# Rework of the first expert's row gathering (slot read plus one-hot products), with PE filler transposes, a Sqrt table preload and delayed weight loads

A Trainium2 kernel in raw Bass, reviewed for correctness before it was run.

## The reference

~~~python
import math
import jax, jax.numpy as jnp
from jax import lax
import numpy as np
D_MODEL = 1024
BATCH = 1
SEQ = 512
DEPTH = 1
DEC_BATCH = 1
DEC_SEQ = 64
PAST_LEN = 512
CHUNK = 64
Q_BLOCK = 128
EPS = 1e-6
R_HEADS = 4
R_DK = 128
R_DV = 2 * R_DK
ROPE_BASE = 10000.0
D_HEADS = 4
D_DH = 128
D_DV = 2 * D_DH
R_QK_W = R_HEADS * R_DK
R_V_W = R_HEADS * R_DV
D_QK_W = D_HEADS * 2 * D_DH
D_V_W = D_HEADS * D_DV
SPLITS = (R_QK_W, R_QK_W, R_V_W, R_V_W, D_QK_W, D_QK_W, D_V_W, D_MODEL, D_MODEL)
SPLIT_POINTS = tuple(int(s) for s in np.cumsum(SPLITS)[:-1])
IN_W = int(sum(SPLITS))
N_GROUPS = 4
EXP_PER_GROUP = 4
N_EXPERTS = N_GROUPS * EXP_PER_GROUP
TOP_K = 2
D_FF = 512
kernel_name = "hybrid_retention_diffattn_hmoe_stream_step"
F32 = jnp.float32
def rmsnorm(x, g):
    xf = x.astype(F32)
    y = xf * lax.rsqrt(jnp.mean(xf * xf, axis=-1, keepdims=True) + EPS)
    return (y * g.astype(F32)).astype(x.dtype)
def retention_log_gamma():
    return jnp.log1p(-jnp.exp2(-5.0 - jnp.arange(R_HEADS, dtype=F32)))
def rotary(x, pos):
    half = x.shape[-1] // 2
    inv = 1.0 / (ROPE_BASE ** jnp.linspace(0.0, 1.0, half, dtype=F32))
    ang = pos.astype(F32)[:, None] * inv[None, :]
    cos = jnp.cos(ang)[None, :, None, :]
    sin = jnp.sin(ang)[None, :, None, :]
    x1, x2 = x[..., :half], x[..., half:]
    return jnp.concatenate([x1 * cos - x2 * sin, x1 * sin + x2 * cos], axis=-1)
def project(h, w_in, pos, g_q, g_k):
    B, T, _ = h.shape
    z = jnp.einsum('btd,de->bte', h, w_in)
    rq, rk, rv, rg, dq, dk, dv, gr, gd = jnp.split(z, SPLIT_POINTS, axis=-1)
    rq = rotary(rq.reshape(B, T, R_HEADS, R_DK).astype(F32), pos)
    rk = rotary(rk.reshape(B, T, R_HEADS, R_DK).astype(F32), pos) * (R_DK ** -0.5)
    rv = rv.reshape(B, T, R_HEADS, R_DV).astype(F32)
    rq, rk, rv = (a.transpose(0, 2, 1, 3) for a in (rq, rk, rv))
    dq = rmsnorm(dq.reshape(B, T, D_HEADS, 2, D_DH), g_q)
    dk = rmsnorm(dk.reshape(B, T, D_HEADS, 2, D_DH), g_k)
    dv = dv.reshape(B, T, D_HEADS, D_DV)
    return rq, rk, rv, rg, dq, dk, dv, gr, gd
def retention_chunk(state, q, k, v, log_gamma):
    L = q.shape[2]
    idx = jnp.arange(L, dtype=F32)
    intra = jnp.exp(log_gamma[:, None, None] * jnp.abs(idx[:, None] - idx[None, :]))
    s = jnp.einsum('bhld,bhmd->bhlm', q, k) * intra[None]
    o = jnp.einsum('bhlm,bhmv->bhlv', s, v)
    inter = jnp.exp(log_gamma[:, None] * (idx[None, :] + 1.0))
    o = o + jnp.einsum('bhld,bhdv->bhlv', q, state) * inter[None, :, :, None]
    wk = jnp.exp(log_gamma[:, None] * (L - 1.0 - idx[None, :]))
    new_state = (state * jnp.exp(log_gamma * L)[None, :, None, None]
                 + jnp.einsum('bhld,bhlv->bhdv', k * wk[None, :, :, None], v))
    return new_state, o
def retention_prompt(q, k, v, log_gamma):
    B, H, T, _ = q.shape
    n_chunks = T // CHUNK
    def to_chunks(a):
        return a.reshape(B, H, n_chunks, CHUNK, a.shape[-1]).transpose(2, 0, 1, 3, 4)
    def step(s, qkv):
        qc, kc, vc = qkv
        return retention_chunk(s, qc, kc, vc, log_gamma)
    s0 = jnp.zeros((B, H, R_DK, R_DV), F32)
    s_fin, o = lax.scan(step, s0, (to_chunks(q), to_chunks(k), to_chunks(v)))
    o = o.transpose(1, 2, 0, 3, 4).reshape(B, H, T, R_DV)
    return o, s_fin
def retention_out(o, rg, g_ret, w_ret_o):
    B, H, T, _ = o.shape
    o = rmsnorm(o, g_ret).transpose(0, 2, 1, 3).reshape(B, T, R_V_W).astype(rg.dtype)
    return jnp.einsum('btv,vd->btd', jax.nn.silu(rg) * o, w_ret_o)
def diff_attend(q, k, v, lam, mask):
    s = jnp.einsum('bqhmd,bkhmd->bhmqk', q, k).astype(F32) * (D_DH ** -0.5)
    if mask is not None:
        s = jnp.where(mask[None, None, None], s, -jnp.inf)
    p = jax.nn.softmax(s, axis=-1)
    a = p[:, :, 0] - lam * p[:, :, 1]
    return jnp.einsum('bhqk,bkhv->bhqv', a, v.astype(F32))
def diff_attn_prompt(q, k, v, lam):
    B, T = q.shape[:2]
    n_blocks = T // Q_BLOCK
    qb = q.reshape(B, n_blocks, Q_BLOCK, D_HEADS, 2, D_DH).swapaxes(0, 1)
    key_chunk = jnp.arange(T) // CHUNK
    def block(args):
        qi, i = args
        q_chunk = (i * Q_BLOCK + jnp.arange(Q_BLOCK)) // CHUNK
        mask = key_chunk[None, :] <= q_chunk[:, None]
        return diff_attend(qi, k, v, lam, mask)
    o = lax.map(block, (qb, jnp.arange(n_blocks)))
    return o.transpose(1, 2, 0, 3, 4).reshape(B, D_HEADS, T, D_DV)
def diff_out(o, g_sub, lam_init, w_diff_o, dtype):
    B, H, T, _ = o.shape
    o = rmsnorm(o, g_sub) * (1.0 - lam_init)
    o = o.transpose(0, 2, 1, 3).reshape(B, T, D_V_W).astype(dtype)
    return jnp.einsum('btv,vd->btd', o, w_diff_o)
def gated_merge(x, y_r, y_d, gr, gd, w_out):
    m = jax.nn.sigmoid(gr) * y_r + jax.nn.sigmoid(gd) * y_d
    return x + jnp.einsum('btd,de->bte', m, w_out)
def hier_moe(h, w_group, b_group, w_expert, b_expert, w_gate, w_up, w_down):
    B, T, D = h.shape
    xt = h.reshape(B * T, D)
    xf = xt.astype(F32)
    g_logits = xf @ w_group.astype(F32) + b_group.astype(F32)
    g_prob = jax.nn.softmax(g_logits, axis=-1)
    g_idx = jnp.argmax(g_logits, axis=-1)
    g_w = jnp.take_along_axis(g_prob, g_idx[:, None], axis=-1)
    e_logits = (xf @ w_expert.astype(F32) + b_expert.astype(F32)).reshape(-1, N_GROUPS, EXP_PER_GROUP)
    e_sel = jnp.take_along_axis(e_logits, g_idx[:, None, None], axis=1)[:, 0]
    e_prob = jax.nn.softmax(e_sel, axis=-1)
    top_v, top_i = lax.top_k(e_prob, TOP_K)
    top_v = top_v / jnp.sum(top_v, axis=-1, keepdims=True)
    global_idx = g_idx[:, None] * EXP_PER_GROUP + top_i
    combine = jnp.sum(jax.nn.one_hot(global_idx, N_EXPERTS, dtype=F32) * (g_w * top_v)[..., None], axis=1)
    y = jnp.zeros((B * T, D), F32)
    for e in range(N_EXPERTS):
        he = jax.nn.silu(xt @ w_gate[e]) * (xt @ w_up[e])
        y = y + combine[:, e:e + 1] * (he @ w_down[e]).astype(F32)
    return y.reshape(B, T, D).astype(h.dtype)
def setup_inputs(seed: int = 0) -> dict:
    key = jax.random.key(seed)
    ks = jax.random.split(key, 32)
    nrm = lambda k, shape, scale: jax.random.normal(k, shape, F32) * scale
    gain = lambda k, shape: 1.0 + 0.02 * jax.random.normal(k, shape, F32)
    L = DEPTH
    return {
        "x_prompt": nrm(ks[0], (BATCH, SEQ, D_MODEL), 1.0),
        "x_sample": nrm(ks[1], (DEC_BATCH, DEC_SEQ, D_MODEL), 1.0),
        "cache_k": nrm(ks[2], (L, DEC_BATCH, PAST_LEN, D_HEADS, 2 * D_DH), 1.0),
        "cache_v": nrm(ks[3], (L, DEC_BATCH, PAST_LEN, D_HEADS, D_DV), 1.0),
        "state_ret": nrm(ks[4], (L, DEC_BATCH, R_HEADS, R_DK, R_DV), 1.0),
        "g_mix": gain(ks[5], (L, D_MODEL)),
        "w_in": nrm(ks[6], (L, D_MODEL, IN_W), D_MODEL ** -0.5),
        "g_q": gain(ks[7], (L, D_DH)),
        "g_k": gain(ks[8], (L, D_DH)),
        "lambda_q1": nrm(ks[9], (L, D_DH), 0.1),
        "lambda_k1": nrm(ks[10], (L, D_DH), 0.1),
        "lambda_q2": nrm(ks[11], (L, D_DH), 0.1),
        "lambda_k2": nrm(ks[12], (L, D_DH), 0.1),
        "g_ret": gain(ks[13], (L, R_DV)),
        "w_ret_o": nrm(ks[14], (L, R_V_W, D_MODEL), R_V_W ** -0.5),
        "g_sub": gain(ks[15], (L, D_DV)),
        "w_diff_o": nrm(ks[16], (L, D_V_W, D_MODEL), D_V_W ** -0.5),
        "w_out": nrm(ks[17], (L, D_MODEL, D_MODEL), D_MODEL ** -0.5),
        "g_ffn": gain(ks[18], (L, D_MODEL)),
        "w_group": nrm(ks[19], (L, D_MODEL, N_GROUPS), D_MODEL ** -0.5),
        "b_group": nrm(ks[20], (L, N_GROUPS), 0.01),
        "w_expert": nrm(ks[21], (L, D_MODEL, N_EXPERTS), D_MODEL ** -0.5),
        "b_expert": nrm(ks[22], (L, N_EXPERTS), 0.01),
        "w_gate": nrm(ks[23], (L, N_EXPERTS, D_MODEL, D_FF), D_MODEL ** -0.5),
        "w_up": nrm(ks[24], (L, N_EXPERTS, D_MODEL, D_FF), D_MODEL ** -0.5),
        "w_down": nrm(ks[25], (L, N_EXPERTS, D_FF, D_MODEL), D_FF ** -0.5),
    }
def reference(x_prompt, x_sample, cache_k, cache_v, state_ret, g_mix, w_in, g_q, g_k,
              lambda_q1, lambda_k1, lambda_q2, lambda_k2, g_ret, w_ret_o, g_sub, w_diff_o,
              w_out, g_ffn, w_group, b_group, w_expert, b_expert, w_gate, w_up, w_down):
    log_gamma = retention_log_gamma()
    xp, xs = x_prompt, x_sample
    Bp, Tp = xp.shape[:2]
    Bs, Ts = xs.shape[:2]
    pos_p = jnp.arange(Tp, dtype=jnp.int32)
    pos_s = PAST_LEN + jnp.arange(Ts, dtype=jnp.int32)
    kp_l, vp_l, sp_l, ks_l, vs_l, ss_l = [], [], [], [], [], []
    for l in range(DEPTH):
        lam_init = 0.8 - 0.6 * math.exp(-0.3 * l)
        lam = (jnp.exp(jnp.sum(lambda_q1[l].astype(F32) * lambda_k1[l].astype(F32)))
               - jnp.exp(jnp.sum(lambda_q2[l].astype(F32) * lambda_k2[l].astype(F32))) + lam_init)
        h = rmsnorm(xp, g_mix[l])
        rq, rk, rv, rg, dq, dk, dv, gr, gd = project(h, w_in[l], pos_p, g_q[l], g_k[l])
        o_r, s_fin = retention_prompt(rq, rk, rv, log_gamma)
        o_d = diff_attn_prompt(dq, dk, dv, lam)
        xp = gated_merge(xp, retention_out(o_r, rg, g_ret[l], w_ret_o[l]),
                         diff_out(o_d, g_sub[l], lam_init, w_diff_o[l], xp.dtype), gr, gd, w_out[l])
        xp = xp + hier_moe(rmsnorm(xp, g_ffn[l]), w_group[l], b_group[l], w_expert[l], b_expert[l],
                           w_gate[l], w_up[l], w_down[l])
        kp_l.append(dk.reshape(Bp, Tp, D_HEADS, 2 * D_DH).astype(x_prompt.dtype))
        vp_l.append(dv.astype(x_prompt.dtype))
        sp_l.append(s_fin.astype(x_prompt.dtype))
        h = rmsnorm(xs, g_mix[l])
        rq, rk, rv, rg, dq, dk, dv, gr, gd = project(h, w_in[l], pos_s, g_q[l], g_k[l])
        s_new, o_r = retention_chunk(state_ret[l].astype(F32), rq, rk, rv, log_gamma)
        k_all = jnp.concatenate([cache_k[l].reshape(Bs, -1, D_HEADS, 2, D_DH).astype(dk.dtype), dk], axis=1)
        v_all = jnp.concatenate([cache_v[l].astype(dv.dtype), dv], axis=1)
        o_d = diff_attend(dq, k_all, v_all, lam, None)
        xs = gated_merge(xs, retention_out(o_r, rg, g_ret[l], w_ret_o[l]),
                         diff_out(o_d, g_sub[l], lam_init, w_diff_o[l], xs.dtype), gr, gd, w_out[l])
        xs = xs + hier_moe(rmsnorm(xs, g_ffn[l]), w_group[l], b_group[l], w_expert[l], b_expert[l],
                           w_gate[l], w_up[l], w_down[l])
        ks_l.append(dk.reshape(Bs, Ts, D_HEADS, 2 * D_DH).astype(x_sample.dtype))
        vs_l.append(dv.astype(x_sample.dtype))
        ss_l.append(s_new.astype(x_sample.dtype))
    return (xp, xs, jnp.stack(kp_l), jnp.stack(vp_l), jnp.stack(sp_l),
            jnp.stack(ks_l), jnp.stack(vs_l), jnp.stack(ss_l))
_drawn_inputs = setup_inputs
def setup_inputs(seed=0):
    import zlib
    import numpy as np
    out = dict(_drawn_inputs(seed))
    spreads = {}
    factors = {'g_k': 2.703,
     'g_ret': 2.899,
     'g_sub': 7.526,
     'b_group': 18.273,
     'b_expert': 16.227,
     'g_ffn': 3.097}
    for name, (base, spread) in spreads.items():
        noise = np.random.default_rng([zlib.crc32(name.encode()), seed]).standard_normal(out[name].shape)
        drawn = base * np.exp(spread * noise) if base else spread * noise
        out[name] = __import__('jax').numpy.asarray(drawn.astype(out[name].dtype))
    for name, factor in factors.items():
        out[name] = (out[name] * factor).astype(out[name].dtype)
    return out
~~~

## The kernel before

This version passed the check below.

Parts that the change does not touch are left out, as marked.

~~~python
import math
import numpy as np
import concourse.bass as bass
from concourse import mybir
P = 128
D_MODEL = 1024
PROMPT = 512
SAMPLE = 64
PAST = 512
CHUNK = 64
TT = 5
PT = PROMPT // P
ROWS = TT * P
REAL = PROMPT + SAMPLE
EPS = 1e-6
H = 4
DK = 128
DV = 256
IN_W = 8192
KC = D_MODEL // P
COLS = 512
NE, NG, EPG = 16, 4, 4
NR = NG + NE
CAP = TT * P
XW = D_MODEL + 32
PAD = NE * CAP
ORDER = (0, PT, 1, 2, 3)
EXPERT = [EPG * (i % NG) + i // NG for i in range(NE)]
D_FF = 512
FK = D_FF // P
BLK = 2048
WR = 4
RAW, SPL = 12, 8
IN_CHUNKS = IN_W // COLS
OUT_CHUNKS = 3 * D_MODEL // COLS
CHUNKS = IN_CHUNKS + OUT_CHUNKS
PURE = 8
BPC = D_MODEL * COLS // P // BLK
N0 = CHUNKS * BPC
EB = 6
PASS_BLOCKS = EB * NE
UNITS = H * TT
KEYS = PROMPT + PAST + SAMPLE
SC = DK ** -0.5
NEG = -1e30
BLOCK = 32
STRIPS = P // BLOCK
TURNED = 16 * STRIPS * TT
LAM_INIT = 0.8 - 0.6 * math.exp(0.0)
SINK = ROWS
FILL_AT = 26
BY_PRODUCT = 3
FIRST_PARTS = ((0, 1), (1, 2), (2, 4), (4, 6), (6, 8))
SECTION = [("k", 4096, 0), ("k", 4608, 512), ("q", 3072, 0), ("q", 3584, 512), ("rq", 0, 0), ("rk", 512, 0),
           ("v", 5120, 0), ("v", 5632, 512), ("rv", 1024, 0), ("rv", 1536, 512), ("gd", 7168, 0), ("gd", 7680, 512),
           ("rg", 2048, 0), ("rg", 2560, 512), ("gr", 6144, 0), ("gr", 6656, 512)]
NORMED = [c for c, (kind, _, _) in enumerate(SECTION) if kind in ("k", "q")]
DVE_CHUNKS = [c for c, (kind, _, _) in enumerate(SECTION) if kind in ("k", "q", "rq", "rk")]
GAMMA = [1.0 - 2.0 ** (-5.0 - h) for h in range(H)]
def shape_constants():
    f = np.float32
    p = np.arange(P)
    tok = np.arange(ROWS).reshape(TT, P).T
    e = np.arange(NE)
    gen = np.concatenate([np.eye(P), (p[:, None] < p[None, :]), np.ones((P, P)), tok,
                          np.tile(CAP * e, (P, 1)), np.tile(NE - e, (P, 1)),
                          PAD + P * (e // EPG % 2) + p[:, None]], axis=1).astype(f)
    empty = np.zeros((2, P, XW), f)
    empty[:, :, D_MODEL] = SINK + np.arange(2 * P).reshape(2, P)
    inv = (f(1.0) / (f(10000.0) ** np.linspace(0.0, 1.0, DK // 2, dtype=f))).astype(f)
    ang = (tok.astype(f)[:, :, None] * inv[None, None, :]).astype(f).astype(np.float64)
# ... lines 72 to 85 left out
    count = np.tile(1 + p, (P, 1)).astype(f)
    return {"c_gen": gen, "c_count": count, "c_rot": rot.reshape(P, -1), "c_ret": ret, "c_empty": empty}
class Steps:
    def __init__(self, eng, sem):
# ... lines 90 to 94 left out
def build(nc, a, o):
    f32, f32r, u32, i32 = mybir.dt.float32, mybir.dt.float32r, mybir.dt.uint32, mybir.dt.int32
    bf16 = mybir.dt.bfloat16
    ALU, ACT, AX = mybir.AluOpType, mybir.ActivationFunctionType, mybir.AxisListType
# ... lines 99 to 106 left out
    W_AT = (nc.sbuf_base + 31) // 32 * 32
# ... lines 108 to 110 left out
    S_AT = end[0]
    s_hi = after("s_hi", [P, KC, ROWS], f32r)
    s_lo = after("s_lo", [P, KC, PROMPT], f32r)
    fold = after("fold", [SAMPLE, COLS], f32)
    gen = after("gen", [P, 3 * P + TT + 3 * NE], f32)
    ident, tri, ones = (gen[:, i * P:(i + 1) * P] for i in range(3))
    tok_id = gen[:, 3 * P:3 * P + TT]
    base16, rank16, pad16 = (gen[:, 3 * P + TT + i * NE:3 * P + TT + (i + 1) * NE] for i in range(3))
    gret, gsub = after("gret", [P, DV], f32), after("gsub", [P, DV], f32)
    GSUB = end[0] - 4 * DV
    gq, gk = after("gq", [P, DK], f32), after("gk", [P, DK], f32)
    w_rs = at("w_rs", [P, KC, 2 * NR], f32r, GSUB)
    w_r = after("w_r", [P, KC, NR], f32)
    assert end[0] <= GSUB + 4 * (DV + 2 * DK)
    end[0] = GSUB + 4 * (DV + 2 * DK)
    r_bias = after("r_bias", [P, NG + NE], f32)
    gffn_col = after("gffn_col", [P, KC], f32)
    lam = after("lam", [P, 4], f32)
    eps = after("eps", [P, 1], f32)
    x2_rms = after("x2_rms", [P, 2, TT], f32)
    x_rstd = after("x_rstd", [P, TT], f32)
    tri16, ones16 = after("tri16", [P, P], bf16), after("ones16", [P, P], bf16)
    stat = after("stat", [P, 5, TT, H], f32)
    neg_max = after("neg_max", [P, UNITS, 2], f32)
    sums = after("sums", [P, UNITS, 2], f32)
    coef = after("coef", [P, UNITS, 2], f32)
    X = end[0]
    stage_at = [X + 10240, X + 20480, X]
    stage = [at(f"stage{i}", [P, TT, COLS], f32, stage_at[i]) for i in range(3)]
    ring = stage[2]
    x_tok = at("x_tok", [P, TT, D_MODEL], f32, X + 30720)
    xT = at("xT", [P, KC, REAL], f32, X + 10240)
    warm = at("warm", [P, COLS], bf16, X + 51200)
    gmix_col = at("gmix_col", [P, KC], f32, X + 59392)
    sq_x = at("sq_x", [P, D_MODEL], f32, X + 98304)
    rot = at("rot", [P, 4, TT, DK // 2], f32, X + 77312)
    rot_tmp = after("rot_tmp", [P, 4, H, DK // 2], f32)
    sq_tmp = after("sq_tmp", [P, 2, COLS], f32)
    assert end[0] <= X + 91136
    od = at("od", [P, TT, D_MODEL], f32, X + 10240)
    turned = [at("turned0", [P, TT, COLS], f32, X + 30720), at("turned1", [P, TT, COLS], f32, X + 58880)]
    kT0, qT0 = at("kT0", [P, 2, KEYS], f32, X + 45056), after("qT0", [P, 2, ROWS], f32)
# ... lines 153 to 237 left out
    ps = nc.alloc_psum_tensor("ps", [P, 8, COLS], f32)
    psf = ps[:, :, :].rearrange("p b c -> p (b c)")
    def scratch(name, rows, cols):
        return nc.dram_tensor(name, (rows, cols), f32, kind="Internal").ap()
# ... lines 242 to 248 left out
    y_dram = o["y"]
    def tiles(ap, c0, c1, t0=0, t1=TT):
        return ap[t0 * P:t1 * P, c0:c1].rearrange("(t p) c -> p t c", p=P)
    def sem(name):
        return nc.alloc_semaphore(name)
# ... lines 254 to 279 left out
    rv_in = [sem("rv_in0"), sem("rv_in1")]
    st_loaded = sem("st_loaded")
    s_ready, s_decayed, kw_ready, qint_ready = sem("s_ready"), sem("s_decayed"), sem("kw_ready"), sem("qint_ready")
    ro_ready, ro_squared, ro_copied = sem("ro_ready"), sem("ro_squared"), sem("ro_copied")
    state_ready, state_evacuated, state_stored = sem("state_ready"), sem("state_evacuated"), sem("state_stored")
    src_ready, src_transposed = sem("src_ready"), sem("src_transposed")
    gate_in = [sem(f"gate_in{i}") for i in range(5)]
    gate_opened, res_in = sem("gate_opened"), [sem(f"res_in{t}") for t in range(TT)]
    p_ready, p_evacuated = sem("p_ready"), sem("p_evacuated")
    wrs_ready, x2_squared, x2_rooted = sem("wrs_ready"), sem("x2_squared"), sem("x2_rooted")
    y_init, slots_empty = sem("y_init"), sem("slots_empty")
    logits_ready, top_ready, exps_ready = sem("logits_ready"), sem("top_ready"), sem("exps_ready")
    sel_ready, pos_ready, npass_ready = sem("sel_ready"), sem("pos_ready"), sem("npass_ready")
    row_ready, dispatched, meta_ready = sem("row_ready"), sem("dispatched"), sem("meta_ready")
    x_loaded = [sem("x_loaded0"), sem("x_loaded1")]
    slots_ready, onehot_ready = sem("slots_ready"), sem("onehot_ready")
    sample_kept, rows_a_in = sem("sample_kept"), sem("rows_a_in")
    x_tr, xhi_ready, xlo_ready = sem("x_tr"), sem("xhi_ready"), sem("xlo_ready")
    silu_ready, act_ready = sem("silu_ready"), sem("act_ready")
    a_tr, ahi_ready, alo_ready = sem("a_tr"), sem("ahi_ready"), sem("alo_ready")
    y_evac, y_scattered = sem("y_evac"), [sem("y_scattered0"), sem("y_scattered1")]
    y_half_ready, y_half_landed = sem("y_half_ready"), sem("y_half_landed")
    def chunk_block(n):
        c, half = divmod(n, BPC)
        if c < IN_CHUNKS:
            w, c0 = a["w_in"][0], SECTION[c][1]
        else:
            p, j = divmod(c - IN_CHUNKS, 2)
            w, c0 = a[("w_diff_o", "w_ret_o", "w_out")[p]][0], j * COLS
        return w[half * 512:(half + 1) * 512, c0:c0 + COLS].rearrange("(k p) c -> p k c", p=P)
    PASS0 = N0 - 2
    assert PASS_BLOCKS % RAW == 0 and PASS_BLOCKS % SPL == 0 and N0 % WR == 0
    def number(j, i, q):
        return PASS0 + PASS_BLOCKS * j + EB * i + q
    def expert_block(i, q):
        return EB * i + q - 2
    RAW_ORDER, HI_ORDER = [6, 7, 2, 3, 0, 1, 4, 5] + list(range(SPL, RAW)), [2, 3, 0, 1] + list(range(WR, SPL))
    LAST = N0 - 2
    DENSE_LOADS = [len(range(r, LAST, WR)) for r in range(WR)] + [1, 1] + [0] * (RAW - WR - 2)
    def dense_raw(n):
        return n % WR if n < LAST else WR + n - LAST
    def dense_hi_at(n):
        return n % WR if n < LAST else SPL + n - LAST
    def lo_of(i, q):
        return lo_slots[RAW_ORDER[expert_block(i, q) % RAW]]
    def hi_of(i, q):
        return hi_slots[HI_ORDER[expert_block(i, q) % SPL]]
    def raw_of(i, q):
        return raw_slots[RAW_ORDER[expert_block(i, q) % RAW]]
# ... lines 329 to 344 left out
    def split_hi(act, j, i, q):
        m = expert_block(i, q)
        act.wait_ge(full_of(i, q), 16 * loads_of(j, i, q))
        if not isinstance(j, int) or m >= SPL:
            act.wait_ge(blocks_used, number(j, i, q) - SPL + 1)
        elif m < WR:
            act.wait_ge(blocks_used, LAST - 1 + HI_ORDER[m] if m >= 2 else LAST - 2)
# ... lines 352 to 394 left out
    V_TILES = (((0, 0),), ((1, 0),), ((2, 0), (0, 1)), ((3, 0), (1, 1)), ((4, 0), (2, 1), (3, 1)))
# ... lines 396 to 430 left out
    def _(sp):
# ... lines 432 to 454 left out
        sp.dma_start(x_tok[0:SAMPLE, PT, :], a["x_sample"][0]).then_inc(x_in[PT], 16)
        sp.dma_start(ident, a["c_gen"][:, 0:P]).then_inc(ident_in, 16)
        sp.dma_start(gen[:, P:], a["c_gen"][:, P:]).then_inc(gen_in, 16)
        def store_turned(c):
            i = DVE_CHUNKS.index(c)
            kind, _, c0 = SECTION[c]
            sp.wait_ge(z_turned, i + 1)
            for q in range(STRIPS):
                columns = zT[kind][c0:c0 + COLS, :].rearrange("(j a) (t q b) -> q a t j b", a=BLOCK, q=STRIPS, b=BLOCK)
                blocks = turned[i % 2][q * BLOCK:(q + 1) * BLOCK, :, :].rearrange("a t (j b) -> a t j b", b=BLOCK)
                for t in range(TT):
                    sp.dma_start(columns[q][:, t], blocks[:, t]).then_inc(turned_stored[i % 2], 16)
        for n in range(4, N0):
# ... lines 468 to 471 left out
            if 0 <= g < NG:
                e = EPG * g
                sp.dma_start(x_slots[e * CAP:(e + EPG) * CAP, :].rearrange("(e c) x -> c e x", e=EPG)[0:P, :, :],
                             a["c_empty"][g % 2].unsqueeze(1).to_broadcast([P, EPG, XW])).then_inc(slots_empty, 16)
            elif g == NG:
                both = a["c_empty"].rearrange("s p x -> (s p) x")
                sp.dma_start(x_slots[PAD:PAD + 2 * P, :], both).then_inc(slots_empty, 16)
                sp.dma_start(y_dram[SINK:SINK + 2 * P, :], both[:, 0:D_MODEL]).then_inc(y_init, 16)
        def expert_load(j, i, q, e, kind, part):
            m = expert_block(i, q)
            if j is None and m < RAW:
                if m < 2:
                    sp.wait_ge(p_evacuated, TT * (m + 1))
                elif m < WR:
                    sp.wait_ge(blocks_used, LAST - 2)
                elif m < SPL:
                    sp.wait_ge(blocks_used, LAST - 1 + m - WR)
                elif m == SPL:
                    sp.wait_ge(y_init, 16 * TT)
                    sp.wait_ge(sample_kept, 16)
                    sp.wait_ge(row_ready, TT)
                    sp.wait_ge(x_loaded[1], 16)
                elif m == SPL + 2:
                    sp.wait_ge(x_loaded[0], 16)
            else:
                sp.wait_ge(blocks_used, number(0 if j is None else j, i, q) - RAW + 1)
            w, e = a[kind][0], EXPERT[e]
            if kind == "w_down":
                src = w[e, part * 256:(part + 1) * 256, :].rearrange("(p k) c -> p k c", p=P)
                dst = raw_of(i, q).rearrange("p (k c) -> p k c", k=2)
            else:
                src = w[e, part * 512:(part + 1) * 512, :].rearrange("(p k) c -> p k c", p=P)
                dst = raw_of(i, q).rearrange("p (k c) -> p k c", k=4)
            sp.dma_start(dst, src).then_inc(full_of(i, q), 16)
        def keep_x2(t):
            sp.wait_ge(p_evacuated, x2_done(t))
            sp.dma_start(y_dram[t * P:(t + 1) * P, :], x2[:, t, :]).then_inc(sample_kept if t == PT else y_init, 16)
        def expert_pass(j):
            for i in range(NE):
# ... lines 511 to 529 left out
    def _(pool):
# ... lines 531 to 565 left out
        def load_gate(kind, half, i):
            c0 = half * COLS
            dma(gate[i][:, :, :], tiles(z[kind], c0, c0 + COLS)).then_inc(gate_in[i], 16)
        def load_residual(t):
            if t == 0:
                for k in range(2):
                    dma(res0[k][:, :], a["x_prompt"][0, 0:P, k * COLS:(k + 1) * COLS]).then_inc(res_in[0], 16)
            elif t < PT:
                dma(rows_out[:, t, 0:D_MODEL], a["x_prompt"][0, t * P:(t + 1) * P, :]).then_inc(res_in[t], 16)
            else:
                dma(rows_out[0:SAMPLE, t, 0:D_MODEL], a["x_sample"][0]).then_inc(res_in[t], 16)
        for c, (kind, _, c0) in enumerate(SECTION[0:PURE]):
            if c == PURE - 1:
# ... lines 579 to 589 left out
            elif kind in "kv":
                dma(tiles(z[kind], c0, c0 + COLS, 0, PT), stage[c % 3][:, 0:PT, :]).then_inc(stage_stored[c % 3], 16)
                dma(z[kind][PROMPT:REAL, c0:c0 + COLS], stage[c % 3][0:SAMPLE, PT, :])\
                    .then_inc(stage_stored[c % 3], 16)
            else:
                dma(tiles(z[kind], c0, c0 + COLS), stage[c % 3][:, :, :]).then_inc(stage_stored[c % 3], 16)
            if c == 4:
                for n, name in enumerate(("lambda_q1", "lambda_k1", "lambda_q2", "lambda_k2")):
# ... lines 598 to 602 left out
        for u in range(TT * PURE, TT * IN_CHUNKS):
# ... lines 604 to 662 left out
            pool.wait_ge(z_evacuated, u + 1)
            dma(z[kind][t * P:(t + 1) * P, c0:c0 + COLS], ring[:, t, :]).then_inc(ring_stored[t], 16)
        pool.wait_ge(state_evacuated, UNITS)
        for k in range(TT):
# ... lines 667 to 674 left out
        store_states(H - 1)
        dma(gffn[:, :], a["g_ffn"][0].partition_broadcast(P)).then_inc(router_in, 16)
        pool.wait_ge(src_ready, TT)
        dma(count_up[:, :], a["c_count"]).then_inc(router_in, 16)
# ... lines 679 to 689 left out
        for n, t in enumerate(ORDER):
            rows = P if t < PT else SAMPLE
            if n == TT - BY_PRODUCT:
                pool.wait_ge(dispatched, 16 * 2 * n)
                pool.wait_ge(sample_kept, 16)
                dma(rows_a[:, :], x_slots[CAP * EXPERT[0]:CAP * EXPERT[0] + P, 0:D_MODEL]).then_inc(rows_a_in, 16)
            pool.wait_ge(row_ready, n + 1)
            if n == TT - BY_PRODUCT:
                pool.wait_ge(rows_a_in, 16)
            for k in range(2):
                pool.indirect_dma_start(out=x_slots,
                                        out_offset=bass.IndirectOffsetOnAxis(ap=dest[0:rows, t, k:k + 1], axis=0),
                                        in_=rows_out[0:rows, t, :], in_offset=None).then_inc(dispatched, 16)
        pool.wait_ge(dispatched, 16 * 2 * TT)
        def load_rows(j, i):
            if j == 0:
                dma(x_exp[i % 2][:, :], x_slots[CAP * EXPERT[i]:CAP * EXPERT[i] + P, :]).then_inc(x_loaded[i % 2], 16)
            else:
                pool.indirect_dma_start(out=x_exp[i % 2][:, :], out_offset=None, in_=x_slots,
                                        in_offset=bass.IndirectOffsetOnAxis(ap=slot_at[:, EXPERT[i]:EXPERT[i] + 1], axis=0))\
                    .then_inc(x_loaded[i % 2], 16)
        def scatter(i, e):
            pool.wait_ge(y_evac, 2 * (e + 1))
            if e >= 2:
                pool.wait_ge(y_scattered[i % 2], 16 * (e // 2))
            pool.indirect_dma_start(out=y_dram, out_offset=bass.IndirectOffsetOnAxis(ap=s_idx[:, i:i + 1], axis=0),
                                    in_=y_exp[i % 2][:, :], in_offset=None, compute_op=ALU.add)\
                .then_inc(y_scattered[i % 2], 16)
        def scatter_half(c, e, landed):
            pool.wait_ge(y_evac, 2 * e + c + 1)
            pool.wait_ge(y_scattered[(NE - 1) % 2], 16 * (e // 2))
# ... lines 721 to 724 left out
        def expert_pass(j):
            e0 = NE * j
            if j:
                pool.wait_ge(slots_ready, j)
            if j == 0:
                pool.wait_ge(x_tr, 2)
                load_rows(j, 1)
            load_rows(j, 0)
# ... lines 733 to 737 left out
            for i in range(NE):
                if i + 2 < NE:
                    pool.wait_ge(x_tr, 2 * (e0 + i + 1))
                    pool.wait_ge(meta_ready, e0 + i + 1)
                    load_rows(j, i + 2)
# ... lines 743 to 765 left out
    def _(act):
        own = Steps(act, act_step)
        roots = [0]
        def root():
            roots[0] += 1
            act.wait_ge(ms_ready, roots[0])
            nc.scalar.activation(stat[:, 2, :, :], stat[:, 1, :, :], ACT.Sqrt).then_inc(rms_ready, 1)
        def lower_half(bank):
            nc.scalar.copy(fold[:, :], ps[SAMPLE:P, bank, :]).then_inc(fold_ready, 1)
        def first_load(i):
            k0, k1 = FIRST_PARTS[i]
# ... lines 777 to 885 left out
        def square_x2(t):
            rows = slice(0, P if t < PT else SAMPLE)
            act.wait_ge(p_evacuated, x2_done(t))
            nc.scalar.activation(psf[rows, 3 * COLS:5 * COLS], x2[rows, t, :], ACT.Square,
                                 accum_out=stat[rows, 0, t, 0:1]).then_inc(x2_squared, 1)
        def root_x2(t):
            rows = slice(0, P if t < PT else SAMPLE)
            act.wait_ge(x2_squared, ORDER.index(t) + 1)
            nc.scalar.activation(x2_rms[rows, 0, t:t + 1], stat[rows, 0, t, 0:1], ACT.Sqrt, scale=1.0 / D_MODEL,
                                 bias=eps[rows, 0:1]).then_inc(x2_rooted, 1)
        def exps(t):
            rows = slice(0, P if t < PT else SAMPLE)
# ... lines 898 to 905 left out
        for c in range(PURE):
            kind = SECTION[c][0]
            for t in range(TT):
                if c == PURE - 1 and t == 1:
                    act.wait_ge(lam_dots, 1)
                    nc.scalar.activation(lam[:, 2:4], lam[:, 0:2], ACT.Exp).then_inc(lam_exps, 1)
                evacuate_z(c, t)
                if c in NORMED:
# ... lines 914 to 989 left out
        source_hi(3, PT)
        for n, t in enumerate(ORDER):
            if n:
                square_x2(ORDER[n - 1])
                source_hi(4, ORDER[n - 1])
                root_x2(ORDER[n - 1])
            if t == PT:
                lower_half_of(4)
                lower_half_of(5)
            if n in (2, 3):
                split_hi(act, 0, 0, n)
            if n == PT:
                source_hi(4, t, (0,))
            if n:
                exps(ORDER[n - 1])
        source_hi(4, ORDER[PT], (1,))
        square_x2(ORDER[PT])
        root_x2(ORDER[PT])
        split_hi(act, 0, 0, 4)
        exps(ORDER[PT])
        split_hi(act, 0, 0, 5)
        def x_parts(i, e):
            for half in range(2):
                act.wait_ge(x_tr, 2 * e + half + 1)
                if isinstance(e, int) and e == 1 and half == 1:
                    act.wait_ge(blocks_used, number(0, 0, 6))
                nc.scalar.copy(x_hi[:, 4 * half:4 * half + 4, :],
                               ps[:, rows_bank(e, half), :].rearrange("p (k c) -> p k c", k=4)).then_inc(xhi_ready, 1)
        def gate_silu(j, i, e):
            act.wait_ge(blocks_used, number(j, i, 4 if not isinstance(i, int) or i > 0 else 6))
            nc.scalar.activation(silu[:, :], ps[:, gate_bank(e), :], ACT.Silu).then_inc(silu_ready, 1)
# ... lines 1021 to 1023 left out
        def weigh(j, i, step, q_end):
# ... lines 1025 to 1032 left out
            for c in range(2):
                if i == NE - 1 and c == 1:
                    act.wait_ge(blocks_used, number(j, step, q_end))
                nc.scalar.activation(y_exp[i % 2][:, c * COLS:(c + 1) * COLS], ps[:, (0 if i == NE - 1 else 2) + c, :], ACT.Copy,
                                     scale=slot_w[:, i:i + 1]).then_inc(y_evac, 1)
        def step(j, i, last=False):
            e = NE * j + i
            gate_silu(j, i, e)
# ... lines 1041 to 1081 left out
    def _(dve):
        own = Steps(dve, dve_step)
        v = nc.vector
        roots = [0]
        def ask_root(src, count):
            roots[0] += 1
            v.tensor_scalar(stat[:, 1, :, :], src, 1.0 / count, EPS, ALU.mult, ALU.add).then_inc(ms_ready, 1)
        def take_root():
            dve.wait_ge(rms_ready, roots[0])
            own(v.reciprocal(stat[:, 3, :, :], stat[:, 2, :, :]))
        def source_lo(s, t, halves=(0, 1)):
            for half in halves:
# ... lines 1094 to 1099 left out
                v.tensor_tensor(lo, ps[:, source_bank(u), :].rearrange("p (k c) -> p k c", k=4)[:, :, 0:rows],
                                hi.bitcast(f32), ALU.subtract).then_inc(slo_ready, 1)
        def sum_halves(bank, n):
            dve.wait_ge(fold_ready, n + 1)
            return v.tensor_tensor(fold[:, :], ps[0:SAMPLE, bank, :], fold[:, :], ALU.add)
# ... lines 1105 to 1153 left out
        def lambdas():
            dve.wait_ge(lam_loaded, 64)
            own(v.tensor_tensor(lam_in[:, 0::2, :], lam_in[:, 0::2, :], lam_in[:, 1::2, :], ALU.mult))
            v.tensor_reduce(lam[:, 0:2], lam_in[:, 0::2, :], AX.X, ALU.add).then_inc(lam_dots, 1)
            dve.wait_ge(lam_exps, 1)
            own(v.tensor_tensor(lam[:, 0:1], lam[:, 2:3], lam[:, 3:4], ALU.subtract))
# ... lines 1160 to 1341 left out
        def evacuate_out(x, t):
# ... lines 1343 to 1352 left out
            else:
                dve.wait_ge(res_in[t], 32 if t == 0 else 16)
                g_t = rows_out[rows, t, cols] if t else res0[k][:, :]
            product_t = ps[rows, out_unit(x, t) % 2, :] if t < PT else fold[:, :]
            if p == 0:
                v.tensor_tensor(out, product_t, g_t, ALU.mult).then_inc(p_evacuated, 1)
            elif p == 1:
                own(v.tensor_tensor(g_t, product_t, g_t, ALU.mult))
                v.tensor_tensor(out, out, g_t, ALU.add).then_inc(p_evacuated, 1)
            else:
                v.tensor_tensor(x2[rows, t, cols], product_t, g_t, ALU.add).then_inc(p_evacuated, 1)
        for x in range(4):
            c = IN_CHUNKS + x
            for t in range(TT):
                if x == 0 and t == 0:
                    take_root()
                evacuate_out(x, t)
                if t in (1, 2):
                    dense_lo(dve, 2 * c + 1 + t)
                if x == 0:
                    gated_ro(t)
                if x == 2 and t == 3:
                    router_weights()
                if x == 3 and t == 3:
                    dense_lo(dve, LAST)
                if x % 2 == 1 and t >= 1:
                    source_lo(2 + x // 2, t - 1)
                if x == 2 and t == 0:
                    source_lo(2, PT)
        def rows_of_tile(t):
            rows = slice(0, P if t < PT else SAMPLE)
            v.scalar_tensor_tensor(rows_out[rows, t, 0:D_MODEL], x2[rows, t, :], x2_rms[rows, 1, t:t + 1],
                                   gffn[rows, :], ALU.mult, ALU.mult)
        def root_of_tile(t):
            rows = slice(0, P if t < PT else SAMPLE)
            dve.wait_ge(x2_rooted, ORDER.index(t) + 1)
            own(v.reciprocal(x2_rms[rows, 1, t:t + 1], x2_rms[rows, 0, t:t + 1]))
        def choose(t):
            rows = slice(0, P if t < PT else SAMPLE)
            rstd, got = x2_rms[rows, 1, t:t + 1], ps[:, 2, t * 2 * NR:(t + 1) * 2 * NR]
            dve.wait_ge(logits_ready, ORDER.index(t) + 1)
            if t == PT:
                own(v.tensor_copy(fold[:, 0:2 * NR], got[SAMPLE:P, :]))
                own(v.tensor_tensor(fold[:, 0:2 * NR], got[0:SAMPLE, :], fold[:, 0:2 * NR], ALU.add))
                got = fold
            own(v.scalar_tensor_tensor(lt[rows, :], got[rows, 0:NR], rstd, r_bias[rows, :], ALU.mult, ALU.add))
            own(v.scalar_tensor_tensor(lt[rows, :], got[rows, NR:2 * NR], rstd, lt[rows, :], ALU.mult, ALU.add))
            own(v.tensor_reduce(top[rows, 0:1], lt[rows, 0:NG], AX.X, ALU.max))
# ... lines 1401 to 1419 left out
        def place_first(t):
            rows = slice(0, P if t < PT else SAMPLE)
            dve.wait_ge(pos_ready, ORDER.index(t) + 1)
            own(v.tensor_tensor(place[rows, :], ps[rows, 7, t * NE:(t + 1) * NE], base16[rows, :], ALU.add))
            n = ORDER.index(t) - (TT - BY_PRODUCT)
            if n >= 0:
                own(v.scalar_tensor_tensor(slot1[rows, :], place[rows, EXPERT[0]:EXPERT[0] + 1], 1.0 - CAP * EXPERT[0],
                                           sel[rows, t, EXPERT[0]:EXPERT[0] + 1], ALU.add, ALU.mult))
                v.tensor_scalar(onehot[rows, n, :], count_up[rows, :], slot1[rows, :], None, ALU.is_equal)\
                    .then_inc(onehot_ready, 1)
        def place_rows(t):
            rows = slice(0, P if t < PT else SAMPLE)
            w_out = rows_out[rows, t, D_MODEL + 1:D_MODEL + 1 + NE]
            own(v.tensor_tensor(placed[rows, :, :], pair[rows, :, :],
                                place[rows, :].unsqueeze(1).to_broadcast([rows.stop, 2, NE]), ALU.mult))
# ... lines 1435 to 1444 left out
        source_lo(3, PT)
        v.memset(rows_out[:, :, D_MODEL + 1 + NE:XW], 0.0)
        v.tensor_copy(rows_out[:, :, D_MODEL:D_MODEL + 1], tok_id.unsqueeze(2))
        for n, t in enumerate(ORDER):
            if n:
# ... lines 1450 to 1452 left out
                place_rows(ORDER[n - 2])
            evacuate_out(4, t)
            if n:
                root_of_tile(ORDER[n - 1])
                rows_of_tile(ORDER[n - 1])
                choose(ORDER[n - 1])
            if n == PT:
                source_lo(4, t, (0,))
            evacuate_out(5, t)
            if n in (2, 3):
                split_lo(dve, 0, 0, n)
        place_first(ORDER[PT - 1])
        source_lo(4, ORDER[PT], (1,))
        place_rows(ORDER[PT - 1])
        root_of_tile(ORDER[PT])
        rows_of_tile(ORDER[PT])
        choose(ORDER[PT])
        place_first(ORDER[PT])
        place_rows(ORDER[PT])
        def count_slots():
            dve.wait_ge(pos_ready, TT + 1)
            totals = ps[:, 7, TT * NE:(TT + 1) * NE]
            own(v.tensor_reduce(cmax[:, 0:1], totals, AX.X, ALU.max))
            for k in range(1, TT):
                own(v.tensor_scalar(cmax[:, k:k + 1], cmax[:, 0:1], float(P * k), None, ALU.is_gt))
            own(v.tensor_reduce(cmax[:, 5:6], cmax[:, 1:TT], AX.X, ALU.add))
            v.tensor_scalar(npass[0:1, 0:1], cmax[0:1, 5:6], 1.0, None, ALU.add).then_inc(npass_ready, 1)
            own(v.tensor_scalar(left[:, :], totals, pad16[:, 0:1], float(PAD), ALU.subtract, ALU.add))
            own(v.tensor_tensor(slot_row[:, :], base16, pad16, ALU.subtract))
            own(v.tensor_scalar(slot_row[:, :], slot_row[:, :], tok_id[:, 0:1], None, ALU.add))
        def next_slots():
            own(v.tensor_scalar(left[:, :], left[:, :], -float(P), None, ALU.add))
            own(v.tensor_scalar(slot_row[:, :], slot_row[:, :], float(P), None, ALU.add))
            own(v.scalar_tensor_tensor(place[:, :], left[:, :], 0.0, slot_row[:, :], ALU.is_gt, ALU.mult))
            v.tensor_tensor(slot_at[:, :], place[:, :], pad16, ALU.add).then_inc(slots_ready, 1)
        def row_notes(i):
            row = x_exp[i % 2][:, D_MODEL:D_MODEL + 1]
            if i == NE - 1:
                for c in range(2):
                    v.tensor_scalar(s_half[:, c:c + 1], row, 2.0, float(c), ALU.mult, ALU.add)
            else:
                v.tensor_copy(s_idx[:, i:i + 1], row)
            v.tensor_copy(slot_w[:, i:i + 1], x_exp[i % 2][:, D_MODEL + 1 + EXPERT[i]:D_MODEL + 2 + EXPERT[i]]).then_inc(meta_ready, 1)
        def x_parts(i, e):
            for half in range(2):
# ... lines 1498 to 1507 left out
        def act_lo(i, e):
            dve.wait_ge(ahi_ready, e + 1)
            v.tensor_tensor(a_parts(i)[1], ps[:, 4, :].rearrange("p (k c) -> p k c", k=FK),
                            a_parts(i)[0].bitcast(f32), ALU.subtract).then_inc(alo_ready, 1)
        def step(j, i, last=False):
            e = NE * j + i
            gated(e)
# ... lines 1515 to 1521 left out
        SLOT_STEPS = 3
        before = [own.n]
        def expert_pass(j):
# ... lines 1525 to 1528 left out
            if isinstance(j, int):
# ... lines 1530 to 1532 left out
                for q in (6, 7):
                    split_lo(dve, j, 0, q)
                dve.wait_ge(x_loaded[0], 16)
                row_notes(0)
                x_parts(1, NE * j + 1)
# ... lines 1538 to 1557 left out
    def _(pe):
# ... lines 1559 to 1698 left out
        def ret_scores(r):
# ... lines 1700 to 1707 left out
            mm(ps[0:rows, 2 + r % 2, 0:P], rkT[h % 2][:, t * P:t * P + rows], rqT[h % 2][:, t * P:(t + 1) * P],
               start=True, stop=True).then_inc(s_ready, 1)
        def ret_out(r):
            h, t = divmod(r, TT)
# ... lines 1712 to 1763 left out
        def logits(t, halves=(0, 1)):
# ... lines 1765 to 1771 left out
            if halves[-1]:
                last.then_inc(logits_ready, 1)
        def positions(n):
            pe.wait_ge(sel_ready, n + 1)
            if n:
                pe.wait_ge(row_ready, n)
            out = ps[:, 7, ORDER[n] * NE:(ORDER[n] + 1) * NE]
            for s in range(n + 1):
                last = mm(out, (tri16 if s == n else ones16)[:, :], sel[:, ORDER[s], :], start=s == 0, stop=s == n)
            last.then_inc(pos_ready, 1)
        def route(n):
            if n:
                next_source(5, ORDER[n - 1])
            if n >= 2:
                positions(n - 2)
        for x in range(4):
            for t in range(TT):
# ... lines 1789 to 1794 left out
        for n, t in enumerate(ORDER):
            dense(3, IN_CHUNKS + 4, t, p_ready, within=lambda: route(n))
            if n == 0:
                next_source(3, PT)
            else:
                logits(ORDER[n - 1])
            if n == PT:
                pe.wait_ge(p_evacuated, out_unit(4, t) + 1)
                source(4, t, x2[:, t, :], (0,))
            dense(3, IN_CHUNKS + 5, t, p_ready)
        def rows_of(half, k):
            return slice(4 * half * P + k, 4 * (half + 1) * P, 4)
        def placed_rows(n, half):
            t = ORDER[TT - BY_PRODUCT + n]
            pe.wait_ge(onehot_ready, n + 1)
            for k in range(4):
                last = mm(ps[:, half, k * P:(k + 1) * P], rows_out[:, t, rows_of(half, k)], onehot[:, n, :],
                          start=n == 0 and k == 0, stop=n == BY_PRODUCT - 1 and k == 3)
            return last
        def slot_rows(half):
            pe.wait_ge(rows_a_in, 16)
            for k in range(4):
                mm(ps[:, half, k * P:(k + 1) * P], rows_a[:, rows_of(half, k)], ident, start=False, stop=False)
        positions(PT - 1)
        logits(ORDER[PT], (0,))
        pe.wait_ge(p_evacuated, x2_done(ORDER[PT]))
        source(4, ORDER[PT], x2[:, ORDER[PT], :], (1,))
        placed_rows(0, 0)
        logits(ORDER[PT], (1,))
        placed_rows(0, 1)
        for half in range(2):
            placed_rows(1, half)
        positions(PT)
        for half in range(2):
            slot_rows(half)
            placed_rows(2, half).then_inc(x_tr, 1)
        pe.wait_ge(row_ready, TT)
        for s in range(TT):
            last = mm(ps[:, 7, TT * NE:(TT + 1) * NE], ones16[:, :], sel[:, s, :], start=s == 0, stop=s == TT - 1)
        last.then_inc(pos_ready, 1)
        def rows_in(j, i):
            e = NE * j + i
            pe.wait_ge(x_loaded[i % 2], 16 * (NE // 2 * j + i // 2 + 1))
            pe.wait_ge(xlo_ready, 2 * e)
            for half in range(2):
                for k in range(4):
                    rows_of = slice(4 * half * P + k, 4 * (half + 1) * P, 4)
                    last = transpose(ps[:, 5 + half, k * P:(k + 1) * P], x_exp[i % 2][:, rows_of], ident)
                last.then_inc(x_tr, 1)
        def up_gate(j, i, e, q0, first=False):
            if not first:
                pe.wait_ge(act_ready, e)
# ... lines 1847 to 1863 left out
        def acts_in(e):
            pe.wait_ge(act_ready, e + 1)
            for k in range(FK):
                rows_of = slice(2 * P * (k // 2) + k % 2, 2 * P * (k // 2 + 1), 2)
                last = transpose(ps[:, 4, k * P:(k + 1) * P], act_t[:, rows_of], ident)
            last.then_inc(a_tr, 1)
        def down(j, i, e, q0, first=False, between=False):
            pe.wait_ge(alo_ready, e + 1)
            if not first:
# ... lines 1873 to 1925 left out
_INS = ["x_prompt", "x_sample", "cache_v", "state_ret", "w_in", "g_q", "g_k", "lambda_q1",
        "lambda_k1", "lambda_q2", "lambda_k2", "g_ret", "w_ret_o", "g_sub", "w_diff_o", "w_out", "g_ffn", "w_group",
        "b_group", "w_expert", "b_expert", "w_gate", "w_up", "w_down"]
_OUTS = {"y": (SINK + 2 * P, D_MODEL), "k_new": (REAL, D_MODEL), "v_new": (REAL, D_MODEL),
         "s_prompt": (H, DK, DV), "s_sample": (H, DK, DV)}
def kernel(**inputs):
# ... lines 1932 to 1938 left out
    for name, arr in [(n, inputs[n]) for n in _INS] + list(by_row.items()) + list(shape_constants().items()):
        arr = np.ascontiguousarray(arr)
        arrays[f"in_{name}"] = arr
        ins[name] = nc.dram_tensor(f"in_{name}", arr.shape, mybir.dt.from_np(arr.dtype), kind="ExternalInput").ap()
    outs = {n: nc.dram_tensor(f"out_{n}", s, mybir.dt.float32, kind="ExternalOutput").ap() for n, s in _OUTS.items()}
# ... lines 1944 to 1950 left out
~~~

## The change

The first expert's transposed rows are built in PSUM from rows already dispatched to DRAM plus one-hot products for tiles still in flight. The change cuts the product tiles from three to two, reads the dispatched rows back as an exact PE transpose that opens the accumulation, and splits the last tile's row scaling so the first half can start early. Filler transposes are meant to keep the PE clock up, a dummy Sqrt loads the activation table ahead of need, and two weight loads wait until the row scatters are done. Expert 0 now loads only its 32 metadata columns, since its data columns come from the PSUM path.

~~~diff
--- before.py
+++ after.py
@@ -48,9 +48,9 @@
 TURNED = 16 * STRIPS * TT
 LAM_INIT = 0.8 - 0.6 * math.exp(0.0)
 SINK = ROWS
 FILL_AT = 26
-BY_PRODUCT = 3
+BY_PRODUCT = 2
 FIRST_PARTS = ((0, 1), (1, 2), (2, 4), (4, 6), (6, 8))
 SECTION = [("k", 4096, 0), ("k", 4608, 512), ("q", 3072, 0), ("q", 3584, 512), ("rq", 0, 0), ("rk", 512, 0),
            ("v", 5120, 0), ("v", 5632, 512), ("rv", 1024, 0), ("rv", 1536, 512), ("gd", 7168, 0), ("gd", 7680, 512),
            ("rg", 2048, 0), ("rg", 2560, 512), ("gr", 6144, 0), ("gr", 6656, 512)]
@@ -124,9 +124,10 @@
     assert end[0] <= GSUB + 4 * (DV + 2 * DK)
     end[0] = GSUB + 4 * (DV + 2 * DK)
     r_bias = after("r_bias", [P, NG + NE], f32)
     gffn_col = after("gffn_col", [P, KC], f32)
-    lam = after("lam", [P, 4], f32)
+    lam_spare = after("lam", [P, 8], f32)
+    lam, spare = lam_spare[:, 0:4], lam_spare[:, 4:5]
     eps = after("eps", [P, 1], f32)
     x2_rms = after("x2_rms", [P, 2, TT], f32)
     x_rstd = after("x_rstd", [P, TT], f32)
     tri16, ones16 = after("tri16", [P, P], bf16), after("ones16", [P, P], bf16)
@@ -291,9 +292,9 @@
     logits_ready, top_ready, exps_ready = sem("logits_ready"), sem("top_ready"), sem("exps_ready")
     sel_ready, pos_ready, npass_ready = sem("sel_ready"), sem("pos_ready"), sem("npass_ready")
     row_ready, dispatched, meta_ready = sem("row_ready"), sem("dispatched"), sem("meta_ready")
     x_loaded = [sem("x_loaded0"), sem("x_loaded1")]
-    slots_ready, onehot_ready = sem("slots_ready"), sem("onehot_ready")
+    slots_ready, onehot_ready, last_row = sem("slots_ready"), sem("onehot_ready"), sem("last_row")
     sample_kept, rows_a_in = sem("sample_kept"), sem("rows_a_in")
     x_tr, xhi_ready, xlo_ready = sem("x_tr"), sem("xhi_ready"), sem("xlo_ready")
     silu_ready, act_ready = sem("silu_ready"), sem("act_ready")
     a_tr, ahi_ready, alo_ready = sem("a_tr"), sem("ahi_ready"), sem("alo_ready")
@@ -485,8 +486,10 @@
                 elif m < WR:
                     sp.wait_ge(blocks_used, LAST - 2)
                 elif m < SPL:
                     sp.wait_ge(blocks_used, LAST - 1 + m - WR)
+                    if m >= SPL - 2:
+                        sp.wait_ge(dispatched, 16 * 2 * TT)
                 elif m == SPL:
                     sp.wait_ge(y_init, 16 * TT)
                     sp.wait_ge(sample_kept, 16)
                     sp.wait_ge(row_ready, TT)
@@ -701,9 +704,11 @@
                                         out_offset=bass.IndirectOffsetOnAxis(ap=dest[0:rows, t, k:k + 1], axis=0),
                                         in_=rows_out[0:rows, t, :], in_offset=None).then_inc(dispatched, 16)
         pool.wait_ge(dispatched, 16 * 2 * TT)
         def load_rows(j, i):
-            if j == 0:
+            if j == 0 and i == 0:
+                dma(x_exp[0][:, D_MODEL:XW], x_slots[CAP * EXPERT[0]:CAP * EXPERT[0] + P, D_MODEL:XW]).then_inc(x_loaded[0], 16)
+            elif j == 0:
                 dma(x_exp[i % 2][:, :], x_slots[CAP * EXPERT[i]:CAP * EXPERT[i] + P, :]).then_inc(x_loaded[i % 2], 16)
             else:
                 pool.indirect_dma_start(out=x_exp[i % 2][:, :], out_offset=None, in_=x_slots,
                                         in_offset=bass.IndirectOffsetOnAxis(ap=slot_at[:, EXPERT[i]:EXPERT[i] + 1], axis=0))\
@@ -1001,8 +1006,9 @@
             if n == PT:
                 source_hi(4, t, (0,))
             if n:
                 exps(ORDER[n - 1])
+        own(nc.scalar.activation(spare, eps[:, :], ACT.Sqrt))
         source_hi(4, ORDER[PT], (1,))
         square_x2(ORDER[PT])
         root_x2(ORDER[PT])
         split_hi(act, 0, 0, 4)
@@ -1378,12 +1384,12 @@
                 if x % 2 == 1 and t >= 1:
                     source_lo(2 + x // 2, t - 1)
                 if x == 2 and t == 0:
                     source_lo(2, PT)
-        def rows_of_tile(t):
+        def rows_of_tile(t, c0=0, c1=D_MODEL):
             rows = slice(0, P if t < PT else SAMPLE)
-            v.scalar_tensor_tensor(rows_out[rows, t, 0:D_MODEL], x2[rows, t, :], x2_rms[rows, 1, t:t + 1],
-                                   gffn[rows, :], ALU.mult, ALU.mult)
+            return v.scalar_tensor_tensor(rows_out[rows, t, c0:c1], x2[rows, t, c0:c1], x2_rms[rows, 1, t:t + 1],
+                                          gffn[rows, c0:c1], ALU.mult, ALU.mult)
         def root_of_tile(t):
             rows = slice(0, P if t < PT else SAMPLE)
             dve.wait_ge(x2_rooted, ORDER.index(t) + 1)
             own(v.reciprocal(x2_rms[rows, 1, t:t + 1], x2_rms[rows, 0, t:t + 1]))
@@ -1464,11 +1470,12 @@
         place_first(ORDER[PT - 1])
         source_lo(4, ORDER[PT], (1,))
         place_rows(ORDER[PT - 1])
         root_of_tile(ORDER[PT])
-        rows_of_tile(ORDER[PT])
         choose(ORDER[PT])
+        rows_of_tile(ORDER[PT], 0, COLS)
         place_first(ORDER[PT])
+        rows_of_tile(ORDER[PT], COLS).then_inc(last_row, 1)
         place_rows(ORDER[PT])
         def count_slots():
             dve.wait_ge(pos_ready, TT + 1)
             totals = ps[:, 7, TT * NE:(TT + 1) * NE]
@@ -1806,29 +1813,36 @@
             return slice(4 * half * P + k, 4 * (half + 1) * P, 4)
         def placed_rows(n, half):
             t = ORDER[TT - BY_PRODUCT + n]
             pe.wait_ge(onehot_ready, n + 1)
+            if n == BY_PRODUCT - 1 and half:
+                pe.wait_ge(last_row, 1)
             for k in range(4):
                 last = mm(ps[:, half, k * P:(k + 1) * P], rows_out[:, t, rows_of(half, k)], onehot[:, n, :],
-                          start=n == 0 and k == 0, stop=n == BY_PRODUCT - 1 and k == 3)
+                          start=False, stop=n == BY_PRODUCT - 1 and k == 3)
             return last
         def slot_rows(half):
             pe.wait_ge(rows_a_in, 16)
             for k in range(4):
-                mm(ps[:, half, k * P:(k + 1) * P], rows_a[:, rows_of(half, k)], ident, start=False, stop=False)
+                mm(ps[:, half, k * P:(k + 1) * P], rows_a[:, rows_of(half, k)], ident, start=k == 0, stop=False,
+                   is_transpose=True)
+        def keep_busy(bank, count):
+            for _ in range(count):
+                transpose(ps[:, bank, 0:P], ident, ident)
         positions(PT - 1)
         logits(ORDER[PT], (0,))
         pe.wait_ge(p_evacuated, x2_done(ORDER[PT]))
         source(4, ORDER[PT], x2[:, ORDER[PT], :], (1,))
-        placed_rows(0, 0)
+        keep_busy(1, 12)
         logits(ORDER[PT], (1,))
-        placed_rows(0, 1)
-        for half in range(2):
-            placed_rows(1, half)
-        positions(PT)
         for half in range(2):
             slot_rows(half)
-            placed_rows(2, half).then_inc(x_tr, 1)
+            placed_rows(0, half)
+        positions(PT)
+        pe.wait_ge(x2_squared, TT)
+        keep_busy(3, 6)
+        for half in range(2):
+            placed_rows(1, half).then_inc(x_tr, 1)
         pe.wait_ge(row_ready, TT)
         for s in range(TT):
             last = mm(ps[:, 7, TT * NE:(TT + 1) * NE], ones16[:, :], sel[:, s, :], start=s == 0, stop=s == TT - 1)
         last.then_inc(pos_ready, 1)
~~~

## The check

The check is the build for the chip, then a run in the instruction-level simulator with its race detector on. The run must end, and the outputs must be finite and agree with the reference within bounds. The ways it can end:

A. it passes
B. a data race: two accesses to the same memory (SBUF, PSUM or DRAM) that nothing orders, a PSUM bank conflict among them
C. a semaphore race: a wait that different increments can meet, or an increment or clear that is not ordered with a wait and can change what the wait sees
D. deadlock or hang: instructions wait on each other for ever, whether the build finds the cycle, the simulator stops, or the run times out
E. NaN or inf turns up in an output or on the way
F. wrong values: finite, but they differ from the reference by more than the check allows
G. a read of memory that was never written or still holds another tile's data, or an access out of bounds
H. the build refuses the kernel: no space, an operand or instruction that the hardware rules do not allow, or a check of the builder such as low-precision accumulation
I. the chip stops the program with an error

## The review, before the run

**Accumulation in banks 0 and 1.** This is the largest semantic change. `slot_rows` now goes first with `start=k==0` and `is_transpose=True`, and every `placed_rows` matmul has `start=False`.
- The k=0 transpose clears the written-bits of the whole bank. Transposes k=1..3 find clear bits in their own columns and overwrite. Both product tiles must then add.
- The adding works only if an fp32 transpose sets its bits. The Trainium skill, "PSUM — Partial Sum Buffer", reports that fp32 transposes do and that the never-accumulates behaviour belongs to 1- and 2-byte elements. `rows_a`, `ident` and `ps` are used here as fp32.
- If the simulator treated transposes otherwise, tiles 0, 4 and 1 would be lost for expert 0. The `mm` helper is also hidden and must accept `is_transpose`.

**Tile bookkeeping with BY_PRODUCT = 2.** ORDER is (0,4,1,2,3).
- The pool reads `rows_a` at n=3, after `dispatched` 16·2·3 = 96, so tiles 0, 4 and 1 are in DRAM.
- It waits for `rows_a_in` before scattering tile 2, so no row is counted twice.
- `placed_rows(0)` uses ORDER[3]=2 and `placed_rows(1)` uses ORDER[4]=3. `place_first` writes onehot slots 0 and 1 for the same tiles. `onehot_ready` reaches 2 and the waits are 1 and 2.

**rows_out of tile 3.** `rows_of(0,k)` covers columns 0..511, written before the second `onehot_ready` on the in-order DVE. `rows_of(1,k)` covers 512..1023, guarded by `pe.wait_ge(last_row, 1)`. The earlier version also relied on a later DVE increment to publish `rows_of_tile`. The pool's scatter waits for `row_ready` 5, which comes after both halves.

**Filler transposes.**
- `keep_busy(1, 12)` follows the wait on `x2_done(ORDER[PT])`, so bank 1 has been evacuated. `slot_rows(1)` later clears that bank. The half-open logits group is in bank 2 and is untouched.
- `keep_busy(3, 6)` meets ACT's Square scratch in banks 3 and 4. `pe.wait_ge(x2_squared, TT)` is met by exactly five `square_x2` calls, the last on tile 3. No later ACT or DVE access to bank 3 is visible before the expert matmuls, which follow on PE itself.

**Deadlock.**
- PE's `rows_a_in` needs `row_ready` 3, which DVE gives inside its loop at n=4.
- `positions(PT)` needs `sel_ready` 5 and `row_ready` 4. Both need only PE work issued earlier, `positions(3)`, `source(4, 3, …, (1,))` and `logits` among it.
- `square_x2(3)` needs `source(4, 3, …, (1,))`, also issued earlier on PE.
- SP now waits for `dispatched` 160 at m=6 and 7. That needs `sample_kept`, so `keep_x2(PT)` must precede m=6 on SP. Its place is hidden, but its source is ready at n=1, while m=6 already waited for `blocks_used` LAST+1 at the end of n=4. An earlier place is natural. Blocks 2 and 3, needed by `split_hi` before `exps(3)`, load before m=6.

**Partial load of x_exp[0].** `row_notes(0)` reads only columns from D_MODEL on. Expert 0's data comes through `x_tr` from `placed_rows`. Later uses of the buffer load whole rows. `x_loaded[0]` still gains 16 per load.

**Preload.** `spare` is column 4 of the widened `lam` and nothing else touches it. `eps` is already read on all 128 partitions. `own` counts and waits for its own step. `lam` as a slice still indexes like other views. The widening adds at most 16 bytes, so space is a small risk.

**Overlays, least trusted.** Moving `rows_of_tile(3)` behind `choose(3)` removes its order before ACT's work after `exps(3)`. `split_hi(…, 5)` writes a hi slot already used by the dense phase. `x_hi` half 0 may now be written while DVE still reads `gffn` columns 512 and up. If `x_hi` lies exactly on `gffn`, the halves match and it is safe; a different overlay could race. The address map is hidden. Raw slots from m=8 still wait for `row_ready` TT and `x_loaded[1]`.

**Numerics.** The transpose is exact, products are one-hot, and unused slots hold zeros from `c_empty`.

A 0.76, B 0.07, C 0.02, D 0.04, E 0.01, F 0.04, G 0.02, H 0.03, I 0.01

Forecast: A

## The result

The version passed the check. It also gave the right result on a Trainium2 chip.

## Which parts matter

Each of these was run through the same check:

- the change without its part at lines 1817 to 1830 (from `mm(ps[:, half, k * P:(k + 1) * P], rows_a[:, rows_of(half, k)], ident,`) of the kernel before: was refused by the build ("IndexError: tuple index out of range /   line 1953, in kernel: build(nc, ins, outs) /   line 1564, in build: @block.tensor")

## Why

**Opening the accumulation.** In `slot_rows` the flag `start=k == 0` is true only for the k=0 transpose, so that one clears the written-bits of the whole bank. Transposes k=1 to 3 then find clear bits in their own columns and overwrite. Both `placed_rows` calls use `start=False` and must add. That needs an fp32 transpose to set its bits, which the Trainium skill, "PSUM — Partial Sum Buffer", reports as measured. Had `placed_rows` kept `start=n == 0 and k == 0` in the new order, tile 2's first product would have cleared the bank. The rows of tiles 0, 4 and 1 would then be lost on the chip (not run).

**Constant and call sites.** With `BY_PRODUCT = 2`, `t = ORDER[TT - BY_PRODUCT + n]` gives `ORDER[3]` for n=0 and `ORDER[4]` for n=1. The one run with a part left out kept the old lines 1817 to 1830, which still call `placed_rows(2, half)`. That asks for `ORDER[5]` in a five-element tuple, which fits "IndexError: tuple index out of range" in the `@block.tensor` part. The build stopped there, so this run shows the coupling and says nothing of the accumulation, the fillers or the timing.

**Order of PE and DVE.** On PE, `positions(PT)` stands before `placed_rows(1, half)`. On DVE, `place_first(ORDER[PT])` first waits for `pos_ready` 5 and then raises `onehot_ready` to 2. PE raises the former before it waits for the latter. With the two PE lines exchanged, PE would wait for `onehot_ready` 2 and DVE for `pos_ready` 5 for ever (not run).

**Split row scaling.** `rows_of(0, k)` covers columns 0 to 511. DVE writes them before the instruction that raises `onehot_ready` to 2. Columns 512 to 1023 come after it, and `pe.wait_ge(last_row, 1)` guards them before the second half's products. Without that wait PE could read them early (not run). The pool's scatter of tile 3 waits for `row_ready` 5, which follows both halves.

**Late weight loads.** SP waits for `dispatched` 160 only from `m >= SPL - 2`, that is m=6 and 7. On ACT, `split_hi(act, 0, 0, 4)` needs block m=2 and stands before `exps(ORDER[PT])`, which tile 3's placing appears to need. Block 2 loads ahead of the new wait. Had the wait started at m=2, SP would wait for the scatters, the scatters for `row_ready` 5, and ACT for block 2 (not run).

**Fillers.** `keep_busy(1, 12)` comes after `pe.wait_ge(p_evacuated, x2_done(ORDER[PT]))` and before `slot_rows(1)` reopens bank 1. `keep_busy(3, 6)` comes after `pe.wait_ge(x2_squared, TT)`. There are five `square_x2` calls, four in the loop and one after it, and their scratch is banks 3 and 4.

**Partial load.** Expert 0's load writes columns from `D_MODEL` on, and `row_notes(0)` reads only those. The load still adds 16 to `x_loaded[0]`. A read of the missing columns would have met unwritten or stale data.

**Not settled.** The address overlays, the place of `keep_x2(PT)` on SP and the banks used by `source` are in lines left out. The pass covers them for this run only. Nothing shown measures whether the fillers or the Sqrt preload save time.

## On a chip

A simulator pass leaves open whether the silicon sets the written-bits on an fp32 transpose as modelled; the Trainium skill, "PSUM — Partial Sum Buffer", reports that it does, and the right result on the chip agrees. Whether the filler transposes keep the array clock up is not measured here, and transpose-mode work has been reported not to count as busy for the clock gate in the way matmuls do. Whether the early Sqrt hides a table load is not measured either.

## The review in hindsight

The forecast was right. The deciding step was "The adding works only if an fp32 transpose sets its bits", closed by the measured behaviour of fp32 transposes rather than by analogy with 2-byte ones. The counts for `onehot_ready`, `last_row`, `x2_squared` and `dispatched` agree with the code.

One detail is off: "Blocks 2 and 3, needed by `split_hi` before `exps(3)`". Only `split_hi(act, 0, 0, 4)`, block 2, stands before `exps(ORDER[PT])`; `split_hi(act, 0, 0, 5)`, block 3, follows it. The conclusion is unchanged, since both load before m=6.

The deadlock section also argued that `positions(PT)` can run, but did not state that it must precede `placed_rows(1, half)`, which is the order that avoids a cycle through `onehot_ready` and `pos_ready`. The overlay doubt about `gffn` was fairly left open, because the addresses of `gffn` and `x_hi` are in lines left out.

## What to carry to other kernels

When the first writer of a PSUM accumulation changes, check that exactly one instruction clears the bank, that every later write to columns already written adds, and that the kind and dtype of the writes that open those columns set the written-bits; an fp32 transpose does, a 2-byte one was measured not to. When a constant decides how many pieces a helper handles, follow every call of that helper with its literal arguments: here the old calls with the new constant ran off a five-element tuple at build time.
